# A change to a kernel

A Trainium2 kernel in raw Bass. Each change is traced through the code before it is run; then its result is given, and at the end why.

## The inputs

From the reference program:

~~~python
D_MODEL = 1024
BATCH = 1
SEQ = 128
DEPTH = 1
DEC_BATCH = 1
DEC_SEQ = 512
PAST_LEN = 128
GRID_W = 64
DN_HEADS = 4
DN_DK = 128
DN_DV = 128
DN_WIDTH = DN_HEADS * DN_DV
DN_CHUNK = 64
SHORT_CONV = 3
HY_WIDTH = D_MODEL // 2
HY_SHORT = 3
HY_EMB = 33
HY_FFN = 64
HY_TARGET = 1e-2
HY_FAST_DECAY = 0.3
HY_SLOW_DECAY = 1.5
N_EXPERTS = 16
EC_FACTOR = 2
EXPERT_FF = D_MODEL
N_MOD = 6
ALPHA = (2 * DEPTH) ** 0.25
BETA = (8 * DEPTH) ** -0.25
LN_EPS = 1e-5
RMS_EPS = 1e-6
QKV_WIDTH = 2 * DN_HEADS * DN_DK + DN_WIDTH
IN_SPLITS = (QKV_WIDTH, DN_WIDTH, 2 * DN_HEADS, 2 * DN_HEADS, 3 * HY_WIDTH, 2 * D_MODEL)
N_IN = QKV_WIDTH + DN_WIDTH + 4 * DN_HEADS + 3 * HY_WIDTH + 2 * D_MODEL
kernel_name = 'hybrid_deltanet_hyena_ec_diffusion_step'
~~~

The reference program's inputs, by name, type and shape:

~~~text
x_prompt: float32 [1, 128, 1024]
x_sample: float32 [1, 512, 1024]
state_delta_fwd: float32 [1, 1, 4, 128, 128]
state_delta_bwd: float32 [1, 1, 4, 128, 128]
c: float32 [1, 1024]
c_ctx: float32 [1024]
w_mod: float32 [1, 1024, 6144]
b_mod: float32 [1, 6144]
w_in: float32 [1, 1024, 5648]
conv_a_w: float32 [1, 3, 1536]
a_log: float32 [1, 2, 4]
dt_bias: float32 [1, 2, 4]
gnorm_w: float32 [1, 128]
conv_b_w: float32 [1, 3, 1536]
conv_b_b: float32 [1, 1536]
hy_w1: float32 [1, 33, 64]
hy_b1: float32 [1, 64]
hy_w2: float32 [1, 64, 64]
hy_b2: float32 [1, 64]
hy_w3: float32 [1, 64, 512]
hy_freq: float32 [1, 64]
hy_bias: float32 [1, 512]
w_up_a: float32 [1, 512, 1024]
w_up_b: float32 [1, 512, 1024]
w_out: float32 [1, 1024, 1024]
ln1_g: float32 [1, 1024]
ln1_b: float32 [1, 1024]
w_router: float32 [1, 1024, 16]
w_e_gate: float32 [1, 16, 1024, 1024]
w_e_up: float32 [1, 16, 1024, 1024]
w_e_down: float32 [1, 16, 1024, 1024]
ln2_g: float32 [1, 1024]
ln2_b: float32 [1, 1024]
~~~

## The kernel

This version passes the check below. Parts that the changes do not touch are left out, as marked.

~~~python
from contextlib import ExitStack
import math
import numpy as np
import concourse.bass as bass
from concourse import mybir
F32 = mybir.dt.float32
U32 = mybir.dt.uint32
ALU = mybir.AluOpType
ACT = mybir.ActivationFunctionType
AX = mybir.AxisListType.X
P = 128
D = 1024
KB = D // P
SEQ_S, SEQ_C = 512, 128
TOK = SEQ_S + SEQ_C
NT = TOK // P
ST = SEQ_S // P
HEADS = 4
E = 16
CAP_S, CAP_C = 2 * SEQ_S // E, 2 * SEQ_C // E
ALPHA = 2.0 ** 0.25
HYW = 512
HY_EMB = 33
FREQ_S, FREQ_C = 3 * SEQ_S // 4, 3 * SEQ_C // 4
FT = FREQ_S // P
# ... lines 26 to 31 left out
for _name, _n in (("cond", KB * 2), ("b_mod", 48), ("conv_a", 36), ("conv_b", 36), ("conv_bb", 12), ("skip", 4),
                  ("gnorm", 1), ("a_log", 8), ("dt_bias", 8), ("hy_b1", 1), ("hy_b2", 1), ("hy_freq", 1),
                  ("w_router", KB * 32), ("w_ba", KB * 32), ("hy_w1", 64), ("hy_w2", 64), ("hy_w3", HYW)):
    PK[_name] = (_at, _n)
    _at += _n
# ... lines 37 to 43 stand in the diff
CK_FIRST = CK["tri_f"][0]
CK_N = _at
FEATS_N = TOK + HYW
def filter_features(l):
    f = np.float32
    t = np.linspace(0.0, 1.0, l, dtype=f)[:, None]
    bands = (HY_EMB - 1) // 2
    w = (f(2.0 * math.pi) * np.arange(l, dtype=f) / f(l))[:, None].astype(f)
    ang = (w * np.linspace(1e-4, bands - 1, bands, dtype=f)[None, :]).astype(f)
    return np.concatenate([t, np.cos(ang), -np.sin(ang)], -1).astype(f).T
def constants():
    ck = np.zeros((P, CK_N), np.float32)
    def put(name, v):
        a, n = CK[name]
        ck[:, a:a + n] = np.asarray(v, np.float32).reshape(P, n)
# ... lines 59 to 62 left out
    put("tri_f", up)
    put("tri_b", up.T)
    put("neg_f", np.where(up, 0.0, -1e30))
    put("neg_b", np.where(up.T, 0.0, -1e30))
    lo = np.zeros((P, LEVELS, P))
    for lev in range(LEVELS):
        b = 1 << lev
        same = (i[:, None] // (2 * b)) == (i[None, :] // (2 * b))
        lo[:, lev] = same & ((i[:, None] % (2 * b)) >= b) & ((i[None, :] % (2 * b)) < b)
# ... lines 72 to 78 stand in the diff
    feats = np.zeros((P, FEATS_N), np.float32)
    feats[:HY_EMB, 0:SEQ_S] = filter_features(SEQ_S)
    feats[:HY_EMB, SEQ_S:TOK] = filter_features(SEQ_C)
    deltas = np.abs(np.linspace(math.log(1e-2) / 1.5, math.log(1e-2) / 0.3, HYW, dtype=np.float32))
    feats[:, TOK:] = deltas[None, :]
    def dft(l, nf):
        period = 2 * nf
        ang = 2 * np.pi * ((np.arange(nf) + 0.5)[None, :] * np.arange(l)[:, None] % period) / period
        fwd = np.stack([np.cos(ang), np.sin(ang)], 1)
# ... lines 88 to 112 left out
def build(nc, T, O):
    ctx = ExitStack()
    with ctx:
        def sb(name, cols):
            return ctx.enter_context(nc.sbuf_tensor(name, [P, cols], F32))
        sems = {}
        def sem(name):
            if name not in sems:
                sems[name] = ctx.enter_context(nc.semaphore(name))
            return sems[name]
        SLOT = KB * 512
        ring = sb("ring", 4 * SLOT)
# ... lines 125 to 128 left out
        modT = sb("modT", 96)
        misc = sb("misc", 2700)
        dec = sb("dec", 13 * 40)
        stats = sb("stats", NT * 12 + NT * 2 + NT + 24 + NT * 16)
        bank = [ctx.enter_context(nc.psum_tensor(f"bank{i}", [P, 512], F32)) for i in range(8)]
        def C(name):
            a, n = CK[name]
            return ck[:, a:a + n]
# ... lines 137 to 139 left out
        def reg(a, n):
            return front[:, a:a + n]
        ident, ones = C("ident"), C("ones")
        eps_ln, eps_q, eps_k = (C("eps")[:, i:i + 1] for i in range(3))
        bn = stats[:, 0:NT * 12].rearrange("p (t s) -> p t s", t=NT)
# ... lines 145 to 187 left out
        state = [reg(W0 + 9216 + 512 * r, 512).rearrange("p (h v) -> p h v", h=HEADS) for r in range(2)]
        zT, oG = R[0], R[1]
        sig = reg(W0, 5120).rearrange("p (b t) -> p b t", b=8)
        mixedT = reg(W0 + 5120, 5120).rearrange("p (b t) -> p b t", b=KB)
        uptmp = misc[:, 0:TOK]
        diag = ck[:, CK_FIRST:CK_FIRST + 2048].rearrange("p (c k f) -> p c k f", c=2, k=KB)
        grow = reg(5120, 2048).rearrange("p (c d) -> p c d", c=2)
        lnrow = reg(W0 + 2048, 2048).rearrange("p (j d) -> p j d", j=2)
# ... lines 196 to 232 stand in the diff
        def wslot(s, k=KB):
            return slot(s).rearrange("p (k n) -> p k n", k=k)
        slot_full = [sem(f"slot_full{i}") for i in range(6)]
        w_in = T["w_in"].rearrange("(k p) n -> p k n", p=P)
        w_mod = T["w_mod"].rearrange("(k p) n -> p k n", p=P)
        w_out = T["w_out"].rearrange("(k p) n -> p k n", p=P)
# ... lines 239 to 254 left out
        CH, last_use, fills = {}, [None] * 6, [0] * 6
        loads = []
        for name, s, src, used, value in chunks:
# ... lines 258 to 263 left out
        block = ctx.enter_context(nc.Block())
        @block.sync
        def _(sp):
            sp.dma_start(pk[:, :], T["packed"]).then_inc(sem("loaded"), 16)
            sp.dma_start(feats[0:HY_EMB, 0:TOK], T["const_feats"][0:HY_EMB, 0:TOK]).then_inc(sem("loaded"), 16)
            sp.dma_start(feats[:, TOK:], T["const_feats"][:, TOK:]).then_inc(sem("loaded"), 16)
            sp.dma_start(ck[:, 0:CK_FIRST], T["const_ck"][:, 0:CK_FIRST]).then_inc(sem("loaded"), 16)
            for n, (s, src, before) in enumerate(loads):
                if before:
                    sp.wait_ge(sem(before[0]), before[1])
                dst = slot(s)
                if src.shape[-1] != SLOT:
                    dst = wslot(s, src.shape[1])
                sp.dma_start(dst, src).then_inc(slot_full[s], 16)
                if n == 4:
                    sp.dma_start(h[:, 0:ST, :], T["x_sample"].rearrange("(t p) d -> p t d", p=P)).then_inc(sem("x_in"), 16)
                    sp.dma_start(h[:, ST, :], T["x_prompt"]).then_inc(sem("x_in"), 16)
                    sp.dma_start(posc, T["pos_col"]).then_inc(sem("x_in"), 16)
                    sp.dma_start(posr, T["pos_row"]).then_inc(sem("x_in"), 16)
                if n == 5:
# ... lines 284 to 296 stand in the diff
                        sp.wait_ge(sem("gu_mm"), e * 2 - (1 if s < 2 else 0))
# ... lines 298 to 314 stand in the diff
                for k in range(KB):
                    i = mm(bank[SPREAD_BANKS[which][2 * c + k // 4]][:, P * (k % 4):P * (k % 4) + P], ones,
                           diag[:, c, k, :])
                i.then_inc(sem("spread_mm"), 1)
        def delta_pe(pe, mm):
            tri = (C("tri_f"), C("tri_b"))
# ... lines 321 to 328 left out
            def tile(p, r, src, hh):
                return src[:, hh, P * TILE[r][p]:P * TILE[r][p] + P]
# ... lines 331 to 335 left out
            for p in range(NT):
# ... lines 337 to 340 left out
                for r in range(2):
                    pe.wait_ge(sem(f"dn_LT{r}"), 4 * (p + 1))
                    heads(r, 0, lambda hh, o: pe.transpose(o, dLnT[r][:, hh, :], ident)).then_inc(sem(f"dn_pe{r}"), 1)
                for lev in range(1, LEVELS):
                    for r in range(2):
# ... lines 346 to 350 left out
                        if lev == KT_LEVEL:
                            dve(r, "AT")
                            heads(r, 3, lambda hh, o: pe.transpose(o, tile(p, r, kT, hh), ident)).then_inc(sem(f"dn_pe{r}"), 1)
# ... lines 354 to 388 left out
        def _(pe):
            def mm(out, lhsT, rhs, k=0, n=1):
                return pe.matmul(out, lhsT, rhs, start=(k == 0), stop=(k == n - 1))
            def full(name):
                pe.wait_ge(slot_full[CH[name][0]], CH[name][1])
            def spectrum(table, src, read, per_output):
                for j in range(FT + 1):
# ... lines 396 to 398 left out
                    for out, cs in ((A, 0), (B, 1)):
                        if j < FT:
                            for t in range(ST):
                                at = 2 * FREQ_S * t + FREQ_S * cs + P * j
                                i = mm(out[:, :], table[:, at:at + P], src[:, t, :], t, ST)
                        else:
                            at = 2 * FREQ_S * ST + FREQ_C * cs
                            i = mm(out[0:FREQ_C, :], table[:, at:at + FREQ_C], src[:, ST, :])
                    i.then_inc(sem("spec_mm"), 1)
            def transpose_tokens(src, ready, read):
                for k in range(KB):
# ... lines 410 to 414 left out
                    pe.transpose(bank[k % 2][:, 0:P], src[:, ST, P * k:P * k + P], ident).then_inc(sem(ready), 1)
            pe.wait_ge(sem("loaded"), 64)
            for layer, (w, rows) in enumerate((("hy_w1", HY_EMB), ("hy_w2", 64))):
# ... lines 418 to 421 left out
                mm(bank[2 * layer + 1][0:64, 0:SEQ_C], K(w)[0:rows, :], rhs[0:rows, SEQ_S:TOK]).then_inc(sem("hid_mm"), 1)
# ... lines 423 to 504 left out
            def spread_head(n, v, A, B, spread):
                o = slice(32 * n, 32 * n + 32)
                mm(bank[A][:, :], C("first_row")[o, :], v[o, 0:SEQ_S])
                mm(bank[B][:, 0:SEQ_C], C("first_row")[o, :], v[o, SEQ_S:TOK]).then_inc(sem(spread), 1)
# ... lines 509 to 519 left out
            for cb in range(4):
# ... lines 521 to 525 left out
                for j in range(2):
                    at = 2 * FT * 512 + SEQ_C * j
# ... lines 528 to 569 left out
            pe.wait_ge(sem("dec"), 2)
# ... lines 571 to 574 left out
            pe.wait_ge(sem("dec"), DEC_G)
# ... lines 576 to 579 left out
            mm(bank[2][:, 64:104], ones, d_g).then_inc(sem("gc_mm"), 1)
# ... lines 581 to 585 left out
            pe.wait_ge(sem("dec"), DEC_ALL)
# ... lines 587 to 606 left out
            for half in range(2):
# ... lines 608 to 620 left out
                for b in range(4):
                    n = 4 * half + b
                    if b == 1:
                        pe.wait_ge(sem("zg"), 2 * (12 + 8 * half))
# ... lines 625 to 627 left out
                    for w, src, A, B in (("upa", oG, banks[0], banks[1]), ("upb", ybT, banks[2], banks[3])):
                        for k in range(4):
                            lw = wslot(CH[w][0], 4)[:, k, P * n:P * n + P]
# ... lines 631 to 647 left out
            pe.wait_ge(sem("xn2"), NT)
# ... lines 649 to 658 left out
            for t in range(NT):
                i = pe.transpose(bank[2 if t < ST else 6][:, P * (t % ST):P * (t % ST) + P], lrow[:, P * t:P * t + P], ident)
            i.then_inc(sem("logit_tr"), 1)
            spread_gate(pe, mm, 1)
            pe.wait_ge(sem("probs"), 1)
# ... lines 664 to 762 stand in the diff
            act.wait_ge(sem("loaded"), 64)
            for t in range(NT):
                A(filt[:, t, :], feats[:, TOK:TOK + 512], ACT.Exp, scale=C("offset")[:, t:t + 1]).then_inc(sem("window"), 1)
# ... lines 766 to 769 left out
            A(cond32[:, :, 0:2], K("cond").rearrange("p (k c) -> p k c", k=KB), ACT.Silu).then_inc(sem("cond"), 1)
# ... lines 771 to 773 left out
            for j in range(FT + 1):
                act.wait_ge(sem("spec_mm"), j + 1)
                r = P if j < FT else FREQ_C
                for cs in range(2):
                    A(fspec[0:r, 2 * j + cs, :], bank[4 + 2 * (j % 2) + cs][0:r, :], ACT.Copy).then_inc(sem("fspec"), 1)
# ... lines 779 to 782 left out
            for j in range(2):
                A(filtnorm[:, j, :], bank[1 + j][:, :], ACT.Copy).then_inc(sem("norm_row"), 1)
            act.wait_ge(sem("h"), 2)
            act.dma_start(h_spill.rearrange("p (t d) -> p t d", t=NT), h).then_inc(sem("spilled"), 16)
            def modulate(dst, mm_done, out, sc, sh):
                for k in range(KB):
                    act.wait_ge(sem(mm_done), k + 1)
                    A(dst[:, k, 0:SEQ_S], bank[2 + k % 2][:, :], ACT.Identity, bias=modT[:, sh + k:sh + k + 1],
                      scale=modT[:, sc + k:sc + k + 1]).then_inc(sem(out), 1)
# ... lines 792 to 794 left out
            def tap(n):
# ... lines 796 to 804 left out
                A(d[:, 0:SEQ_S], bank[n % 2][:, :], ACT.Identity, bias=bias, scale=w).then_inc(sem("tap"), 1)
                A(d[:, SEQ_S:TOK], bank[2 + n % 2][:, 0:SEQ_C], ACT.Identity, bias=bias, scale=w).then_inc(sem("tap"), 1)
            def silu(n):
                act.wait_ge(sem("conv"), 4 * (n + 1))
                d = conv_dst[n][:, n % 4, :]
                A(d, d, ACT.Silu).then_inc(sem("qkv_act"), 1)
            def mod_rows(n):
# ... lines 812 to 814 left out
                A(modrow, bank[6][:, :], ACT.Copy).then_inc(sem("mod_row"), 1)
# ... lines 816 to 819 left out
            for t in range(NT):
                act.wait_ge(sem("uutok_mm"), t + 1)
                A(uuTok[:, t, :], bank[4 + t % 2][:, :], ACT.Copy).then_inc(sem("uutok"), 1)
# ... lines 823 to 830 left out
            def root(v, mm_done, count_, out, **kw):
                act.wait_ge(sem(mm_done), count_)
                A(v[:, 0:SEQ_S], bank[4][:, :], ACT.Sqrt, **kw).then_inc(sem(out), 1)
                A(v[:, SEQ_S:TOK], bank[5][:, 0:SEQ_C], ACT.Sqrt, **kw).then_inc(sem(out), 1)
# ... lines 835 to 869 left out
            act.wait_ge(sem("dec"), 2)
            A(d_tmp.rearrange("p (t x) -> p t x", t=NT), ba[:, :, 0:8], ACT.Exp, scale=-1.0).then_inc(sem("dec_act"), 1)
            A(d_expa[:, 0:8], K("a_log"), ACT.Exp).then_inc(sem("dec_act"), 1)
            act.wait_ge(sem("dec"), DEC_NEG)
# ... lines 874 to 876 left out
            for t in range(NT):
                act.wait_ge(sem("vtok_mm"), t + 1)
                A(vtok[:, t, :], bank[(0, 3)[t % 2]][:, :], ACT.Copy).then_inc(sem("vtok"), 1)
            act.wait_ge(sem("dec"), DEC_GC)
# ... lines 881 to 886 left out
            for p in range(NT):
# ... lines 888 to 891 left out
                if p == 0:
                    act.wait_ge(sem("qk_normal"), 16)
                    act.wait_ge(sem("inv_mm"), 4)
                    for r, name in enumerate(("state_delta_fwd", "state_delta_bwd")):
                        act.dma_start(state[r], T[name].rearrange("h k v -> k h v")).then_inc(sem("state_in"), 16)
# ... lines 897 to 903 left out
                for lev in range(1, LEVELS):
                    for r in range(2):
                        pe_(r, f"W{lev}")
                        A(dW[r], bank4(r, 0), ACT.Copy).then_inc(sem(f"dn_act{r}"), 1)
# ... lines 908 to 915 left out
                for r in range(2):
                    pe_(r, "WT")
                    A(dWT[r], bank4(r, 3), ACT.Copy).then_inc(sem(f"dn_act{r}"), 1)
# ... lines 919 to 924 left out
            def gate(n, f, dst):
                act.wait_ge(sem("proj_mm"), n + 1)
                A(dst[:, 0:SEQ_S], bank[n % 2][:, :], f).then_inc(sem("zg"), 1)
                A(dst[:, SEQ_S:TOK], bank[2 + n % 2][:, 0:SEQ_C], f).then_inc(sem("zg"), 1)
# ... lines 929 to 953 left out
            for j, w in enumerate(("ln1_g", "ln1_b")):
                act.dma_start(lnrow[:, j, :], T[w].to_broadcast([P, D])).then_inc(sem("ln1_in"), 16)
            for t in range(NT):
                for j in range(2):
                    act.wait_ge(sem("moments1"), 2 * t + j + 1)
                    A(rstd[:, t:t + 1], mv[:, t, 1:2], ACT.Sqrt, bias=eps_ln).then_inc(sem("root1"), 1)
            modulate(u2T, "xn2T_mm", "u2T", 32, 24)
# ... lines 961 to 999 stand in the diff
            class Stage:
                def __init__(self, name):
                    self.sem, self.n = sem(name), 0
                def add(self, ins):
                    ins.then_inc(self.sem, 1)
                    self.n += 1
                def settle(self):
                    dve.wait_ge(self.sem, self.n)
            dve.wait_ge(sem("loaded"), 64)
            V.memset(misc[:, 2432:2688], 0.0).then_inc(sem("cond"), 1)
# ... lines 1010 to 1038 left out
            bs, ms = Stage("bn"), Stage("moments")
# ... lines 1040 to 1067 left out
            src = bank[7][:, :].rearrange("p (i j x) -> p j i x", i=4, j=4)
# ... lines 1069 to 1073 left out
            def modulate_prompt(dst, mm_done, out, sc, sh):
                for k in range(KB):
                    dve.wait_ge(sem(mm_done), k + 1)
                    V.tensor_scalar(dst[:, k, SEQ_S:TOK], bank[k % 2][:, 0:SEQ_C], modT[:, 48 + sc + k:48 + sc + k + 1],
                                    modT[:, 48 + sh + k:48 + sh + k + 1], ALU.mult, ALU.add).then_inc(sem(out), 1)
# ... lines 1079 to 1203 left out
            ds, pre_E, pre_LT, os_ = ([Stage(f"{v}{r}") for r in range(2)] for v in ("dn_dve", "dn_E", "dn_LT", "dn_o"))
# ... lines 1205 to 1313 left out
            def diagonals(block):
                for c in range(2):
                    for k in range(KB):
                        at = 48 * c + block + k
# ... lines 1318 to 1320 left out
            for n in range(KB):
                if n == 4:
                    for c in range(2):
                        dve.wait_ge(sem("spread_mm"), c + 1)
                        for j in range(2):
                            V.tensor_copy(grow[:, c, 512 * j:512 * j + 512], bank[SPREAD_BANKS[0][2 * c + j]][:, :]).then_inc(sem("gate_row"), 1)
# ... lines 1327 to 1348 left out
            def residual(t, j, src, tmp, gate_, read, out):
                c = slice(512 * j, 512 * j + 512)
                read.add(V.tensor_tensor(tmp[:, c], src[:, :], gate_[:, c], ALU.mult))
                read.settle()
                out.add(V.scalar_tensor_tensor(h[:, t, c], h[:, t, c], ALPHA, tmp[:, c], ALU.mult, ALU.add))
                out.settle()
                bs.add(V.bn_stats(bn[:, t, 6 * j:6 * j + 6], h[:, t, c]))
            def affine_norm(t, stage, root, nroot, out, rows_in, rows):
                bs.settle()
                stage.add(V.bn_aggr(mv[:, t, :], bn[:, t, :]))
                stage.settle()
                dve.wait_ge(sem(rows_in), 32)
                out.add(V.scalar_tensor_tensor(h[:, t, :], h[:, t, :], mv[:, t, 0:1], rows[:, 0, :], ALU.subtract, ALU.mult))
                dve.wait_ge(sem(root), nroot)
                rs.add(V.reciprocal(rstd[:, t:t + 1], rstd[:, t:t + 1]))
                rs.settle()
                out.settle()
# ... lines 1366 to 1378 left out
            V.tensor_copy(lrow[:, SEQ_S:TOK], bank[5][:, 0:SEQ_C]).then_inc(sem("logit_row"), 1)
            dve.wait_ge(sem("logit_tr"), 1)
            s = Stage("logits")
            for b, t0, t1 in ((2, 0, ST), (6, ST, NT)):
                s.add(V.tensor_reduce(logit[:, t0:t1, :], bank[b][:, 0:P * (t1 - t0)].rearrange("p (t j x) -> p t x j", j=4, x=32)[:, :, 0:E],
                                      AX, ALU.add))
            s.settle()
# ... lines 1386 to 1392 stand in the diff
            s.add(V.reciprocal(rsum, rsum))
            s.settle()
            V.tensor_tensor(probs[:, :, 0:E], probs[:, :, 0:E], rsum.unsqueeze(2).to_broadcast([P, NT, E]), ALU.mult) \
                .then_inc(sem("probs"), 1)
            s = Stage("topk")
            dve.wait_ge(sem("prob_tr"), 1)
# ... lines 1399 to 1475 stand in the diff
    for name, k in named:
        n += k
        out[name] = n
# ... lines 1479 to 1484 left out
DVE, DVE_N = steps(("MU", 2), ("PM0", 2), ("P0", 0), *[v for lev in range(1, LEVELS) for v in
                   (*(((f"PM{lev}", 1),) if lev < LEVELS - 1 else ()), (f"P{lev}", 1),
                    *((("AT", 1),) if lev == 1 else ()), *((("QG", 1),) if lev == 2 else ()))], ("VN", 4))
TILE = ((0, 1, 2, 3, 4), (3, 2, 1, 0, 4))
MOD_TRANSPOSE = {3: 1, 7: 2, 11: 3, 15: 4, 19: 5}
# ... lines 1490 to 1497 stand in the diff
    from concourse.bass_utils import run_bass_kernel_spmd as _run
    nc = _bacc.Bacc("TRN2", target_bir_lowering=False, num_devices=1)
    arr = {k: np.ascontiguousarray(v) for k, v in inputs.items()}
# ... lines 1501 to 1503 left out
    for k in ("ln1_g", "ln1_b", "ln2_g", "ln2_b"):
        arrays[k] = arr[k]
    pk = np.zeros((P, PK_N), np.float32)
    def put(name, v):
        a, n = PK[name]
        v = v.reshape(v.shape[0], -1)
        pk[0:v.shape[0], a:a + v.shape[1]] = v
    def blocks(v, n):
# ... lines 1512 to 1519 left out
    put("a_log", np.tile(arr["a_log"].reshape(1, 8), (P, 1)))
    put("dt_bias", np.tile(arr["dt_bias"].reshape(1, 8), (P, 1)))
# ... lines 1522 to 1536 left out
    T = {k: nc.dram_tensor(k + "_dram", v.shape, F32, kind="ExternalInput").ap() for k, v in arrays.items()}
# ... lines 1538 to 1543 left out
~~~

## The check

Each version is built for the chip and then run in the instruction-level simulator with its race detector on. The run must end, and the outputs must be finite and agree with the reference within bounds. A version can fail by a data race, a semaphore race, a deadlock, NaN or inf, wrong values, a read of memory that it has not written, or a refusal by the build. The simulator fills memory that was never written with NaN and refuses most reads of bytes that still belong to an earlier tile. The race detector takes semaphore waits and drains, with what follows from them, as order. Queue order serves between TensorE's matmuls and transposes, except in the row-tile case below; on another engine it does not order a compute instruction's write after an earlier compute instruction's read, whatever the distance. It also counts as data races, when nothing orders them, two engines on one PSUM bank and 32-partition quadrant, reads included; two matmuls from different row tiles of one tiling mode into one bank and quadrant; and two Pool instructions in which different Q7 cores both read or both write the same 16 partitions, the cores being counted from each operand's start partition. A wait on an engine's compute instruction covers its earlier compute instructions. Most reads of SBUF or PSUM bytes last written under another tensor's name are refused, padding included.

## Change 1, to the kernel above

~~~diff
--- before.py
+++ after.py
@@ -37,7 +37,7 @@
 PK_N = _at
 CK = {}
 _at = 0
-for _name, _n in (("ident", P), ("ones", P), ("eps", 4), ("offset", NT), ("iota", CAP_S), ("first_row", P), ("tri_f", P), ("tri_b", P),
+for _name, _n in (("ident", P), ("ones", P), ("eps", 4), ("offset", NT), ("lane_row", P), ("first_row", P), ("tri_f", P), ("tri_b", P),
                   ("neg_f", P), ("neg_b", P), ("mask_lo", LEVELS * P), ("mask_up", LEVELS * P)):
     CK[_name] = (_at, _n)
     _at += _n
@@ -72,7 +72,8 @@
     put("mask_lo", lo)
     put("mask_up", lo.transpose(2, 1, 0))
     put("first_row", (i % 32 == 0)[:, None] * np.ones(P))
-    put("iota", np.tile(np.arange(CAP_S), (P, 1)))
+    quarter_of, lane = i // 32, i % 32
+    put("lane_row", np.tile(np.where(lane < CAP_C, quarter_of, 4 * TOK + CAP_C * quarter_of + lane - CAP_C), (P, 1)))
     put("eps", np.tile([1e-5, 128e-6, 1e-6, 0.0], (P, 1)))
     off = np.concatenate([np.abs(np.arange(l) - l // 2) / (l // 2) for l in (SEQ_S, SEQ_C)])
     put("offset", -off.reshape(NT, P).T)
@@ -196,37 +197,34 @@
         otmp = reg(10240, 2048).rearrange("p (j d) -> p j d", j=2)
         xn2 = reg(0, 5120).rearrange("p (t d) -> p t d", t=NT)
         u2T = reg(5120, 5120).rearrange("p (k t) -> p k t", k=KB)
-        GA = reg(13312, ST * E * CAP_S).rearrange("p (t c) -> p t c", t=ST)
-        GAc = reg(13312 + ST * E * CAP_S, E * CAP_C)
         EW = 18432
-        rrow, mask, count = (reg(EW + 2048 + TOK * i, TOK)[0:16, :] for i in range(3))
+        rrow = reg(EW + 2048, TOK)[0:16, :]
         lrow = reg(EW, TOK)
         logit = reg(EW + TOK, NT * E).rearrange("p (t e) -> p t e", t=NT)
-        top8 = reg(EW + 2048 + 3 * TOK, 8)[0:16, :]
-        g2row = misc[:, 640:2688].rearrange("p (c d) -> p c d", c=2)
-        probs = dec[:, 0:85].rearrange("p (t e) -> p t e", t=NT)
-        slots = dec[:, 85:170].rearrange("p (t e) -> p t e", t=NT)
+        probs = dec[:, 0:80].rearrange("p (t e) -> p t e", t=NT)
         rmax, rsum = dec[:, 170:175], dec[:, 175:180]
+        CAP = CAP_S + CAP_C
+        top_value = misc[0:16, 640:720]
+        top_index = misc[0:16, 720:800].bitcast(U32)
+        top_token = misc[0:16, 800:880]
+        lane_rows = misc[0:16, 880:1136].rearrange("p (c l) -> p c l", c=2)
+        lane_aff = misc[0:16, 1136:1392].rearrange("p (c l) -> p c l", c=2)
+        gather_row = misc[:, 1392:1408].bitcast(U32)
+        add_row = misc[:, 1408:1440].bitcast(U32).rearrange("p (c e) -> p c e", c=2)
+        aff = misc[:, 1440:1472].rearrange("p (c e) -> p c e", c=2)
+        g2s, g2c = misc[:, 1472:1984], misc[:, 1984:2240]
         def ew(a, n, groups=0):
             v = reg(EW + a, n)
             return v.rearrange("p (g c) -> p g c", g=groups) if groups else v
-        xs, xsc = ew(0, 512), ew(512, 256)
+        xg = reg(13312, D)
         xsT, xcT = ew(768, 512, 8), ew(1280, 256, 8)
-        sil, silc = ew(1536, 512), ew(2048, 256)
+        sil, silc = ew(1536, 512), reg(14336, 256)
         hd, hdc = ew(2304, 512), ew(2816, 256)
         hdT, hdcT = ew(3072, 512, 8), ew(3584, 256, 8)
         ys, ysc = ew(3840, 512), ew(4352, 256)
-        Gs = misc[:, 0:256].rearrange("p (t c) -> p t c", t=ST)
-        Gc = misc[:, 256:288]
-        PAIRS = E * CAP_S // P
-        ysAll = ring[:, 0:PAIRS * D].rearrange("p (j d) -> p j d", j=PAIRS)
-        yscAll = ring[:, 2 * SLOT:2 * SLOT + 2 * D].rearrange("p (j d) -> p j d", j=2)
-        ln2row = ring[:, 2 * SLOT + 2 * D:3 * SLOT].rearrange("p (j d) -> p j d", j=2)
-        CT = ring[:, 3 * SLOT:4 * SLOT].rearrange("p (j t) -> p j t", j=PAIRS)
-        CTc = reg(11264, 256).rearrange("p (j t) -> p j t", j=2)
-        ytmp = reg(5120, 2048).rearrange("p (j d) -> p j d", j=2)
-        ys_dram = nc.dram_tensor("ys_dram", [E * CAP_S, D], F32, kind="Internal").ap()
-        ysc_dram = nc.dram_tensor("ysc_dram", [E * CAP_C, D], F32, kind="Internal").ap()
+        ln2row = reg(0, 2048).rearrange("p (j d) -> p j d", j=2)
+        u_dram = nc.dram_tensor("u_dram", [TOK, D], F32, kind="Internal").ap()
+        y_dram = nc.dram_tensor("y_dram", [TOK + CAP_C, D], F32, kind="Internal").ap()
         h_spill = nc.dram_tensor("h_spill", [P, NT * D], F32, kind="Internal").ap()
         def slot(s):
             return ring[:, s * SLOT:(s + 1) * SLOT] if s < 4 else reg(5120 + (s - 4) * SLOT, SLOT)
@@ -284,13 +282,16 @@
                     sp.dma_start(ck[:, CK_FIRST:], T["const_ck"][:, CK_FIRST:]).then_inc(sem("loaded_delta"), 16)
             w_e = [T[w].rearrange("e (k p) n -> p (e k) n", p=P) for w in ("w_e_gate", "w_e_up", "w_e_down")]
             def load(e, s):
-                src = w_e[s // 2][:, bass.ds(e * KB, KB), 512 * (s % 2):512 * (s % 2) + 512]
-                sp.dma_start(wslot(s), src).then_inc(slot_full[s], 16)
+                src = w_e[s // 2][:, bass.ds(e * KB + 4 * (s % 2), 4), :]
+                sp.dma_start(wslot(s, 4), src).then_inc(slot_full[s], 16)
             for s in range(6):
                 sp.wait_ge(sem(last_use[s][0]), last_use[s][1])
                 if s == 4:
                     sp.wait_ge(sem("router_mm"), 1)
                 load(0, s)
+            sp.wait_ge(sem("u_out"), 16 * NT)
+            sp.dma_start(ln2row[:, 0, :], T["ln2_g"].to_broadcast([P, D])).then_inc(sem("ln2_in"), 16)
+            sp.dma_start(ln2row[:, 1, :], T["ln2_b"].to_broadcast([P, D])).then_inc(sem("ln2_in"), 16)
             with sp.Fori(1, E) as e:
                 for s in range(6):
                     if s < 4:
@@ -298,17 +299,9 @@
                     else:
                         sp.wait_ge(sem("down_mm"), e)
                     load(e, s)
-            sp.wait_ge(sem("gu_mm"), 2 * E)
-            sp.dma_start(ln2row[:, 0, :], T["ln2_g"].to_broadcast([P, D])).then_inc(sem("ln2_in"), 16)
-            sp.dma_start(ln2row[:, 1, :], T["ln2_b"].to_broadcast([P, D])).then_inc(sem("ln2_in"), 16)
-            ys_rows = ys_dram.rearrange("(j p) d -> p j d", p=P)
-            ysc_rows = ysc_dram.rearrange("(j p) d -> p j d", p=P)
-            sp.wait_ge(sem("ys"), 2 * E - 1)
-            sp.dma_start(ysAll[:, 0:PAIRS - 1, :], ys_rows[:, 0:PAIRS - 1, :]).then_inc(sem("ys_back"), 16)
-            sp.dma_start(yscAll[:, 0, :], ysc_rows[:, 0, :]).then_inc(sem("ys_back"), 16)
-            sp.wait_ge(sem("ys_out"), 96 * E + 1)
-            sp.dma_start(ysAll[:, PAIRS - 1, :], ys_rows[:, PAIRS - 1, :]).then_inc(sem("ys_last"), 16)
-            sp.dma_start(yscAll[:, 1, :], ysc_rows[:, 1, :]).then_inc(sem("ys_last"), 16)
+            sp.wait_ge(sem("added"), 32 * E + 1)
+            for t in range(NT):
+                sp.dma_start(h[:, t, :], y_dram[P * t:P * t + P, :]).then_inc(sem(f"y_back{t}"), 16)
         def spread_gate(pe, mm, which):
             for c in range(2):
                 pe.wait_ge(sem("diag"), 16 * which + KB * (c + 1))
@@ -664,99 +657,56 @@
             for t in range(NT):
                 i = pe.transpose(bank[6 + t // 4][0:16, P * (t % 4):P * (t % 4) + P], probs[:, t, 0:E], ident)
             i.then_inc(sem("prob_tr"), 1)
-            pe.wait_ge(sem("slot_row"), 1)
-            for t in range(NT):
-                i = pe.transpose(bank[5][:, 16 * t:16 * t + 16], rrow[:, P * t:P * t + P], ident[0:16, 0:16])
-            i.then_inc(sem("slot_tr"), 1)
-            def gather(n):
-                pe.wait_ge(sem("onehot"), 5 * n + 5)
-                for t in range(ST):
-                    for half in range(2):
-                        mm(bank[3][64 * half:64 * half + 64, :], Gs[:, t, :], xn2[:, t, 512 * half:512 * half + 512], t, ST)
-                for q in range(4):
-                    i = mm(bank[4][32 * q:32 * q + 32, 0:256], Gc, xn2[:, ST, 256 * q:256 * q + 256])
-                i.then_inc(sem("gather_mm"), 1)
-            def gather_transpose(n):
-                pe.wait_ge(sem("gathered"), 2 * n + 2)
-                for j in range(4):
-                    pe.transpose(bank[3][:, P * j:P * j + P], xs[:, P * j:P * j + P], ident)
-                for j in range(2):
-                    i = pe.transpose(bank[4][:, P * j:P * j + P], xsc[:, P * j:P * j + P], ident)
+            pe.wait_ge(sem("token_row"), 1)
+            pe.transpose(bank[5][0:CAP, 0:E], top_token, ident[0:E, 0:E]).then_inc(sem("token_tr"), 1)
+            pe.wait_ge(sem("lane_row"), 1)
+            for c in range(2):
+                pe.transpose(bank[5][:, E * (1 + c):E * (2 + c)], lane_rows[:, c, :], ident[0:E, 0:E])
+                i = pe.transpose(bank[5][:, E * (3 + c):E * (4 + c)], lane_aff[:, c, :], ident[0:E, 0:E])
+            i.then_inc(sem("lane_tr"), 1)
+            def gathered_transpose(n):
+                pe.wait_ge(sem("gathered"), 16 * n + 16)
+                for k in range(KB):
+                    i = pe.transpose(bank[3 + k // 4][:, CAP * (k % 4):CAP * (k % 4) + CAP], xg[0:CAP, P * k:P * k + P], ident[0:CAP, 0:CAP])
                 i.then_inc(sem("xT_mm"), 1)
-            pe.wait_ge(sem("g2row"), 4)
-            pe.wait_ge(sem("slots"), 2)
-            gather(0)
-            gather_transpose(0)
+            pe.wait_ge(sem("g2row"), 6)
+            gathered_transpose(0)
+            pe.wait_ge(sem("lane_rows"), 2)
             with pe.Fori(0, E) as e:
-                pe.wait_ge(sem("xT"), e * 4 + 4)
-                for which, out, outc in ((0, bank[0], bank[2][:, 0:256]), (1, bank[1], bank[5][:, 256:512])):
-                    if which:
-                        pe.wait_ge(sem("ys"), e * 2 + 1)
-                    for half in range(2):
-                        pe.wait_ge(slot_full[2 * which + half], e * 16 + (16 * fills[2 * which + half] + 16))
+                def weights(s):
+                    pe.wait_ge(slot_full[s], e * 16 + (16 * fills[s] + 16))
+                def sample(out, xT, s):
                     for k in range(KB):
+                        if k % 4 == 0:
+                            weights(s + k // 4)
                         for half in range(2):
-                            mm(out[64 * half:64 * half + 64, :], xsT[:, k, :], wslot(2 * which + half)[:, k, :], k, KB)
+                            i = mm(out[64 * half:64 * half + 64, :], xT[:, k, :], wslot(s + k // 4, 4)[:, k % 4, 512 * half:512 * half + 512], k, KB)
+                    return i
+                def prompt(out, xT, s):
                     for k in range(KB):
                         for q in range(4):
-                            i = mm(outc[32 * q:32 * q + 32, :], xcT[:, k, :],
-                                   wslot(2 * which + q // 2)[:, k, 256 * (q % 2):256 * (q % 2) + 256], k, KB)
-                    i.then_inc(sem("gu_mm"), 1)
-                gather(e + 1)
-                pe.wait_ge(sem("hid_e"), e * 2 + 2)
+                            i = mm(out[32 * q:32 * q + 32, :], xT[:, k, :], wslot(s + k // 4, 4)[:, k % 4, 256 * q:256 * q + 256], k, KB)
+                    return i
+                pe.wait_ge(sem("xT"), e * 6 + 6)
+                sample(bank[0], xsT, 0).then_inc(sem("gate_mm"), 1)
+                prompt(bank[2][:, 0:256], xcT, 0).then_inc(sem("gu_mm"), 1)
+                sample(bank[1], xsT, 2).then_inc(sem("up_e_mm"), 1)
+                prompt(bank[5][:, 256:512], xcT, 2).then_inc(sem("gu_mm"), 1)
+                pe.wait_ge(sem("hid_e"), e * 2 + 1)
                 for j in range(4):
                     i = pe.transpose(bank[6][:, P * j:P * j + P], hd[:, P * j:P * j + P], ident)
                 i.then_inc(sem("hidT_mm"), 1)
+                gathered_transpose(e + 1)
+                pe.wait_ge(sem("hid_e"), e * 2 + 2)
                 for j in range(2):
                     i = pe.transpose(bank[2][:, 256 + P * j:256 + P * j + P], hdc[:, P * j:P * j + P], ident)
                 i.then_inc(sem("hidT_mm"), 1)
-                gather_transpose(e + 1)
                 pe.wait_ge(sem("hidT"), e + 1)
-                for half in range(2):
-                    pe.wait_ge(slot_full[4 + half], e * 16 + (16 * fills[4 + half] + 16))
-                for k in range(KB):
-                    for half in range(2):
-                        mm(bank[7][64 * half:64 * half + 64, :], hdT[:, k, :], wslot(4 + half)[:, k, :], k, KB)
+                pe.wait_ge(sem("ys"), e + 1)
+                sample(bank[7], hdT, 4).then_inc(sem("down_s_mm"), 1)
                 pe.wait_ge(sem("hidTc"), e + 1)
-                for k in range(KB):
-                    for q in range(4):
-                        i = mm(bank[5][32 * q:32 * q + 32, 0:256], hdcT[:, k, :],
-                               wslot(4 + q // 2)[:, k, 256 * (q % 2):256 * (q % 2) + 256], k, KB)
-                i.then_inc(sem("down_mm"), 1)
-            pe.wait_ge(sem("weighted"), 5 * E)
-            for j in range(PAIRS):
-                if j >= 4:
-                    pe.wait_ge(sem("ct"), j - 3)
-                for t in range(ST):
-                    i = pe.transpose(bank[(0, 1, 2, 6)[j % 4]][:, P * t:P * t + P], GA[:, t, P * j:P * j + P], ident)
-                i.then_inc(sem("ct_mm"), 1)
-            pe.wait_ge(sem("ct"), PAIRS - 3)
-            for j in range(2):
-                i = pe.transpose(bank[0][:, P * j:P * j + P], GAc[:, P * j:P * j + P], ident)
-            i.then_inc(sem("ct_mm"), 1)
-            pe.wait_ge(sem("ct"), PAIRS)
-            pe.wait_ge(sem("xT"), 4 * E + 4)
-            pe.wait_ge(sem("ys_back"), 32)
-            for n, t in enumerate(SCATTER_ORDER):
-                kn = PAIRS if t < ST else 2
-                if n == 1:
-                    pe.wait_ge(sem("ct"), PAIRS + 1)
-                    pe.wait_ge(sem("ys"), 2 * E + 1)
-                if n == len(SCATTER_ORDER) - 1:
-                    pe.wait_ge(sem("y_read"), 2)
-                steps_ = [(k, half) for k in range(kn) for half in range(2)] if n == 0 else \
-                         [(k, half) for half in range(2) for k in range(kn)]
-                for k, half in steps_:
-                    if n == 0 and k == kn - 1 and half == 0:
-                        pe.wait_ge(sem("ys_last"), 32)
-                    cut = slice(512 * half, 512 * half + 512)
-                    if t < ST:
-                        lw, rhs = CT[:, k, P * t:P * t + P], ysAll[:, k, cut]
-                    else:
-                        lw, rhs = CTc[:, k, :], yscAll[:, k, cut]
-                    i = mm(bank[SCATTER_BANKS[n][half]][:, :], lw, rhs, k, kn)
-                    if k == kn - 1:
-                        i.then_inc(sem("y_mm"), 1)
+                pe.wait_ge(sem("ysc"), e + 1)
+                prompt(bank[5][:, 0:256], hdcT, 4).then_inc(sem("down_mm"), 1)
         @block.scalar
         def _(act):
             A = nc.scalar.activation
@@ -961,39 +911,57 @@
             act.wait_ge(sem("logits"), 4)
             lg = probs[:, :, 0:E]
             A(lg, lg, ACT.Exp).then_inc(sem("exp_logits"), 1)
-            for c in range(2):
-                act.wait_ge(sem("spread_mm"), 2 + c + 1)
-                for j in range(2):
-                    A(g2row[:, c, 512 * j:512 * j + 512], bank[SPREAD_BANKS[1][2 * c + j]][:, :], ACT.Copy).then_inc(sem("g2row"), 1)
-            def copy_gathered(n):
-                act.wait_ge(sem("gather_mm"), n + 1)
-                A(xs, bank[3][:, :], ACT.Copy).then_inc(sem("gathered"), 1)
-                A(xsc, bank[4][:, 0:256], ACT.Copy).then_inc(sem("gathered"), 1)
-            copy_gathered(0)
+            act.wait_ge(sem("spread_mm"), 4)
+            for half in range(2):
+                r = slice(64 * half, 64 * half + 64)
+                A(g2s[r, :], bank[SPREAD_BANKS[1][half]][r, :], ACT.Copy).then_inc(sem("g2row"), 1)
+            for q in range(4):
+                r = slice(32 * q, 32 * q + 32)
+                A(g2c[r, :], bank[SPREAD_BANKS[1][2 + q // 2]][r, 256 * (q % 2):256 * (q % 2) + 256], ACT.Copy).then_inc(sem("g2row"), 1)
+            act.wait_ge(sem("xn2"), NT)
+            for t in range(NT):
+                A(h[:, t, :], h[:, t, :], ACT.Copy, scale=ALPHA).then_inc(sem("scaled"), 1)
             with act.Fori(0, E) as e:
+                act.wait_ge(sem("gate_mm"), e + 1)
+                A(sil, bank[0][:, :], ACT.Silu).then_inc(sem("sil"), 1)
                 act.wait_ge(sem("gu_mm"), e * 2 + 1)
-                A(sil, bank[0][:, :], ACT.Silu).then_inc(sem("sil"), 1)
                 A(silc, bank[2][:, 0:256], ACT.Silu).then_inc(sem("sil"), 1)
-                copy_gathered(e + 1)
                 act.wait_ge(sem("hidT_mm"), e * 2 + 1)
                 A(hdT.rearrange("p (h j) s -> p h j s", h=2), by_block(6, 0, 64, 4), ACT.Copy).then_inc(sem("hidT"), 1)
-                act.wait_ge(sem("down_mm"), e + 1)
-                act.wait_ge(sem("ys_out"), e * 96 + 1)
-                A(ys, bank[7][:, :], ACT.Copy).then_inc(sem("ys"), 1)
-                A(ysc, bank[5][:, 0:256], ACT.Copy).then_inc(sem("ys"), 1)
-                act.wait_ge(sem("ys"), e * 2 + 3)
-                for half in range(2):
-                    act.dma_start(ys_dram[bass.ds(e * CAP_S, CAP_S), 512 * half:512 * half + 512],
-                                  ys[64 * half:64 * half + 64, :]).then_inc(sem("ys_out"), 16)
-                for q in range(4):
-                    act.dma_start(ysc_dram[bass.ds(e * CAP_C, CAP_C), 256 * q:256 * q + 256],
-                                  ysc[32 * q:32 * q + CAP_C, :]).then_inc(sem("ys_out"), 16)
-            for n, t in enumerate(SCATTER_ORDER):
-                act.wait_ge(sem("moments2"), n + 1)
+            for t in range(NT):
+                act.wait_ge(sem("moments2"), t + 1)
                 A(rstd[:, t:t + 1], mv[:, t, 1:2], ACT.Sqrt, bias=eps_ln).then_inc(sem("root2"), 1)
-                act.wait_ge(sem("y"), n + 1)
+                act.wait_ge(sem("y"), t + 1)
                 act.dma_start(O[1][P * t:P * t + P, :] if t < ST else O[0], h[:, t, :]).then_inc(sem("out_done"), 16)
             act.wait_ge(sem("out_done"), 16 * (2 + NT))
+        @block.gpsimd
+        def _(pool):
+            for t in range(NT):
+                pool.wait_ge(sem("xn2"), t + 1)
+                pool.dma_start(u_dram[P * t:P * t + P, :], xn2[:, t, :]).then_inc(sem("u_out"), 16)
+            pool.wait_ge(sem("u_out"), 16 * NT)
+            def gather(n):
+                pool.indirect_dma_start(xg[0:CAP, :], None, u_dram,
+                                        bass.IndirectOffsetOnAxis(ap=gather_row[0:CAP, n:n + 1], axis=0)).then_inc(sem("gathered"), 16)
+            pool.wait_ge(sem("gather_row"), 1)
+            gather(0)
+            for t in range(NT):
+                pool.wait_ge(sem("scaled"), t + 1)
+                pool.dma_start(y_dram[P * t:P * t + P, :], h[:, t, :]).then_inc(sem("y_start"), 16)
+            pool.wait_ge(sem("y_start"), 16 * NT)
+            pool.wait_ge(sem("lane_rows"), 2)
+            y_halves = y_dram.rearrange("t (j d) -> (t j) d", j=2)
+            y_quarters = y_dram.rearrange("t (j d) -> (t j) d", j=4)
+            for e in range(E):
+                pool.wait_ge(sem("xT_mm"), e + 1)
+                gather(min(e + 1, E - 1))
+                pool.wait_ge(sem("ys"), e + 2)
+                pool.wait_ge(sem("added"), 32 * e + 1)
+                pool.indirect_dma_start(y_halves, bass.IndirectOffsetOnAxis(ap=add_row[:, 0, e:e + 1], axis=0), ys, None,
+                                        compute_op=ALU.add).then_inc(sem("added"), 16)
+                pool.wait_ge(sem("ysc"), e + 2)
+                pool.indirect_dma_start(y_quarters, bass.IndirectOffsetOnAxis(ap=add_row[:, 1, e:e + 1], axis=0), ysc, None,
+                                        compute_op=ALU.add).then_inc(sem("added"), 16)
         @block.vector
         def _(dve):
             V = nc.vector
@@ -1386,7 +1354,6 @@
             s.add(V.tensor_reduce(rmax, logit, AX, ALU.max))
             s.settle()
             s.add(V.tensor_tensor(probs[:, :, 0:E], logit, rmax.unsqueeze(2).to_broadcast([P, NT, E]), ALU.subtract))
-            s.add(V.memset(probs[:, :, E:E + 1], 0.0))
             dve.wait_ge(sem("exp_logits"), 1)
             s.add(V.tensor_reduce(rsum, probs[:, :, 0:E], AX, ALU.add))
             s.settle()
@@ -1399,77 +1366,81 @@
             s.add(V.tensor_copy(rrow[:, 0:SEQ_S], bank[6][0:16, :]))
             s.add(V.tensor_copy(rrow[:, SEQ_S:TOK], bank[7][0:16, 0:SEQ_C]))
             s.settle()
-            for a, l, rounds in ((0, SEQ_S, CAP_S // 8), (SEQ_S, SEQ_C, CAP_C // 8)):
-                for _r in range(rounds):
-                    s.add(V.max(top8, rrow[:, a:a + l]))
+            for a, l, at, rounds in ((0, SEQ_S, 0, CAP_S // 8), (SEQ_S, SEQ_C, CAP_S, CAP_C // 8)):
+                row = rrow[:, a:a + l]
+                for r in range(rounds):
+                    eight = slice(at + 8 * r, at + 8 * r + 8)
+                    s.add(V.max(top_value[:, eight], row))
                     s.settle()
-                    s.add(V.match_replace(rrow[:, a:a + l], top8, rrow[:, a:a + l], -1.0))
+                    s.add(V.max_index(top_index[:, eight], top_value[:, eight], row))
+                    s.add(V.match_replace(row, top_value[:, eight], row, -1.0))
                     s.settle()
-            s.add(V.tensor_scalar(mask, rrow, 0.0, None, ALU.is_lt))
-            s.settle()
-            for a, l in ((0, SEQ_S), (SEQ_S, SEQ_C)):
-                s.add(V.tensor_tensor_scan(count[:, a:a + l], mask[:, a:a + l], mask[:, a:a + l], 0.0, ALU.add, ALU.max))
-            s.settle()
-            s.add(V.tensor_tensor(count, count, mask, ALU.mult))
-            s.settle()
-            V.tensor_scalar(rrow, count, -1.0, None, ALU.add).then_inc(sem("slot_row"), 1)
-            dve.wait_ge(sem("slot_tr"), 1)
-            V.tensor_copy(slots[:, :, 0:E], bank[5][:, 0:80].rearrange("p (t e) -> p t e", t=NT)).then_inc(sem("slots"), 1)
-            V.memset(slots[:, :, E:E + 1], -1.0).then_inc(sem("slots"), 1)
+            s.add(V.tensor_copy(top_token[:, 0:CAP_S], top_index[:, 0:CAP_S]))
+            s.add(V.tensor_copy(top_token[:, CAP_S:CAP], top_index[:, CAP_S:CAP]))
+            s.settle()
+            s.add(V.tensor_scalar(top_token[:, CAP_S:CAP], top_token[:, CAP_S:CAP], float(SEQ_S), None, ALU.add))
+            s.settle()
+            V.engine_nop().then_inc(sem("token_row"), 1)
             V.engine_nop().then_inc(sem("ys"), 1)
-            V.engine_nop().then_inc(sem("ys_out"), 1)
-            dve.wait_ge(sem("slots"), 2)
-            def col(v, t, n):
-                return v[:, t, bass.ds(n, 1)]
-            def onehot(n):
-                for t in range(ST):
-                    V.tensor_scalar(Gs[:, t, :], C("iota"), col(slots, t, n), None, ALU.is_equal).then_inc(sem("onehot"), 1)
-                V.tensor_scalar(Gc, C("iota")[:, 0:32], col(slots, ST, n), None, ALU.is_equal).then_inc(sem("onehot"), 1)
+            V.engine_nop().then_inc(sem("ysc"), 1)
+            V.engine_nop().then_inc(sem("added"), 1)
+            for half in range(2):
+                c = slice(64 * half, 64 * half + 64)
+                s.add(V.tensor_scalar(lane_rows[:, 0, c], top_token[:, 0:CAP_S], 2.0, float(half), ALU.mult, ALU.add))
+                s.add(V.tensor_copy(lane_aff[:, 0, c], top_value[:, 0:CAP_S]))
+            s.add(V.tensor_copy(lane_rows[:, 1, :], C("lane_row")[0:16, :]))
+            s.add(V.memset(lane_aff[:, 1, :], 0.0))
+            s.settle()
+            by_lane = [v[:, 1, :].rearrange("p (q l) -> p q l", q=4)[:, :, 0:CAP_C] for v in (lane_rows, lane_aff)]
+            prompt_lanes = [v[:, CAP_S:CAP].unsqueeze(1).to_broadcast([16, 4, CAP_C]) for v in (top_token, top_value)]
+            s.add(V.scalar_tensor_tensor(by_lane[0], prompt_lanes[0], 4.0, by_lane[0], ALU.mult, ALU.add))
+            s.add(V.tensor_copy(by_lane[1], prompt_lanes[1]))
+            s.settle()
+            V.engine_nop().then_inc(sem("lane_row"), 1)
+            dve.wait_ge(sem("token_tr"), 1)
+            V.tensor_copy(gather_row[0:CAP, :], bank[5][0:CAP, 0:E]).then_inc(sem("gather_row"), 1)
+            s.add(V.memset(xcT, 0.0))
+            s.settle()
+            dve.wait_ge(sem("lane_tr"), 1)
+            V.tensor_copy(add_row, bank[5][:, E:3 * E].rearrange("p (c e) -> p c e", c=2)).then_inc(sem("lane_rows"), 1)
+            V.tensor_copy(aff, bank[5][:, 3 * E:5 * E].rearrange("p (c e) -> p c e", c=2)).then_inc(sem("lane_rows"), 1)
+            dve.wait_ge(sem("lane_rows"), 2)
+            dve.wait_ge(sem("g2row"), 6)
             def xT(n):
+                def by_mod(c, block, width):
+                    return modT[:, 48 * c + block:48 * c + block + KB].unsqueeze(2).to_broadcast([P, KB, width])
                 dve.wait_ge(sem("xT_mm"), n + 1)
-                for stage, op in ((0, ALU.mult), (1, ALU.add)):
-                    if stage:
-                        dve.wait_ge(sem("xT"), n * 4 + 2)
-                    for c, (dst, b, blocks, width, halves) in enumerate(((xsT, 3, 4, CAP_S, 2), (xcT, 4, 2, 32, 4))):
-                        src = dst if stage else bank[b][:, 0:P * blocks].rearrange("p (j h s) -> p h j s", j=blocks, s=width)
-                        if stage:
-                            src = src.rearrange("p (h j) s -> p h j s", h=halves)
-                        m = modT[:, 48 * c + (24 if stage else 32):48 * c + (32 if stage else 40)]
-                        m = m.rearrange("p (h j) -> p h j", h=halves).unsqueeze(3).to_broadcast([P, halves, blocks, width])
-                        V.tensor_tensor(dst.rearrange("p (h j) s -> p h j s", h=halves), src, m, op).then_inc(sem("xT"), 1)
-            onehot(0)
+                for c, (dst, a, width) in enumerate(((xsT, 0, CAP_S), (xcT, CAP_S, CAP_C))):
+                    for j in range(2):
+                        src = bank[3 + j][:, 0:4 * CAP].rearrange("p (k s) -> p k s", k=4)[:, :, a:a + width]
+                        V.tensor_tensor(dst[:, 4 * j:4 * j + 4, 0:width], src, by_mod(c, 32, width)[:, 4 * j:4 * j + 4, :], ALU.mult) \
+                            .then_inc(sem("xT"), 1)
+                dve.wait_ge(sem("xT"), n * 6 + 4)
+                for c, (dst, width) in enumerate(((xsT, CAP_S), (xcT, CAP_C))):
+                    V.tensor_tensor(dst[:, :, 0:width], dst[:, :, 0:width], by_mod(c, 24, width), ALU.add).then_inc(sem("xT"), 1)
             xT(0)
             with dve.Fori(0, E) as e:
-                dve.wait_ge(sem("gather_mm"), e + 1)
-                dve.wait_ge(sem("onehot"), e * 5 + 5)
-                onehot(e + 1)
-                for t in range(ST):
-                    V.tensor_scalar(GA[:, t, bass.ds(e * CAP_S, CAP_S)], C("iota"), col(slots, t, e), col(probs, t, e),
-                                    ALU.is_equal, ALU.mult).then_inc(sem("weighted"), 1)
-                V.tensor_scalar(GAc[:, bass.ds(e * CAP_C, CAP_C)], C("iota")[:, 0:CAP_C], col(slots, ST, e), col(probs, ST, e),
-                                ALU.is_equal, ALU.mult).then_inc(sem("weighted"), 1)
+                dve.wait_ge(sem("sil"), e * 2 + 1)
+                dve.wait_ge(sem("up_e_mm"), e + 1)
+                V.tensor_tensor(hd, bank[1][:, :], sil, ALU.mult).then_inc(sem("hid_e"), 1)
                 dve.wait_ge(sem("sil"), e * 2 + 2)
                 dve.wait_ge(sem("gu_mm"), e * 2 + 2)
-                V.tensor_tensor(hd, bank[1][:, :], sil, ALU.mult).then_inc(sem("hid_e"), 1)
                 V.tensor_tensor(hdc, bank[5][:, 256:512], silc, ALU.mult).then_inc(sem("hid_e"), 1)
                 dve.wait_ge(sem("hidT_mm"), e * 2 + 2)
                 V.tensor_copy(hdcT.rearrange("p (h j) s -> p h j s", h=4), by_block(2, 256, 32, 2)).then_inc(sem("hidTc"), 1)
                 xT(e + 1)
-            for j in range(PAIRS + 1):
-                dve.wait_ge(sem("ct_mm"), j + 1)
-                if j < PAIRS:
-                    V.tensor_copy(CT[:, j, :], bank[(0, 1, 2, 6)[j % 4]][:, :]).then_inc(sem("ct"), 1)
-                else:
-                    V.tensor_copy(CTc, bank[0][:, 0:2 * P].rearrange("p (j t) -> p j t", j=2)).then_inc(sem("ct"), 1)
+                dve.wait_ge(sem("down_s_mm"), e + 1)
+                dve.wait_ge(sem("added"), e * 32 + 1)
+                V.scalar_tensor_tensor(ys, bank[7][:, :], aff[:, 0, bass.ds(e, 1)], g2s, ALU.mult, ALU.mult).then_inc(sem("ys"), 1)
+                dve.wait_ge(sem("down_mm"), e + 1)
+                V.scalar_tensor_tensor(ysc, bank[5][:, 0:256], aff[:, 1, bass.ds(e, 1)], g2c, ALU.mult, ALU.mult).then_inc(sem("ysc"), 1)
             s = Stage("resid2")
-            m2, yr = Stage("moments2"), Stage("y_read")
-            dve.wait_ge(sem("g2row"), 4)
-            for n, t in enumerate(SCATTER_ORDER):
-                c = 0 if t < ST else 1
+            m2 = Stage("moments2")
+            for t in range(NT):
+                dve.wait_ge(sem(f"y_back{t}"), 16)
                 for j in range(2):
-                    dve.wait_ge(sem("y_mm"), 2 * n + j + 1)
-                    residual(t, j, bank[SCATTER_BANKS[n][j]], ytmp[:, n % 2, :], g2row[:, c, :], yr, s)
-                affine_norm(t, m2, "root2", n + 1, s, "ln2_in", ln2row)
+                    bs.add(V.bn_stats(bn[:, t, 6 * j:6 * j + 6], h[:, t, 512 * j:512 * j + 512]))
+                affine_norm(t, m2, "root2", t + 1, s, "ln2_in", ln2row)
                 V.scalar_tensor_tensor(h[:, t, :], h[:, t, :], rstd[:, t:t + 1], ln2row[:, 1, :], ALU.mult, ALU.add).then_inc(sem("y"), 1)
 def steps(*named):
     out, n = {}, 0
@@ -1490,8 +1461,6 @@
 DEC_NEG, DEC_G, DEC_GC, DEC_ALL = 6, 11, 15, 16
 HY_BLOCK = (4, 5, 6, 7, 8, 9, 10, 11, 0, 1, 2, 3)
 SPREAD_BANKS = ((4, 5, 6, 7), (0, 1, 3, 4))
-SCATTER_ORDER = (0, 4, 1, 2, 3)
-SCATTER_BANKS = ((3, 4), (0, 1), (2, 6), (5, 7), (3, 4))
 _INS = ["w_mod", "w_in", "w_up_a", "w_up_b", "w_out", "w_e_gate", "w_e_up", "w_e_down"]
 def kernel(**inputs):
     import concourse.bacc as _bacc
~~~

### Trace

1. Hunks in order.
 - Constants: `iota` becomes `lane_row`, P columns wide.
 - Layout: `GA`, `Gs`, `CT` and `ysAll` go. `top_value`, `top_index`, `lane_rows`, `add_row`, `aff`, `g2s`, `g2c` appear in `misc`. `xg` is `reg(13312, D)` and `silc` is `reg(14336,256)`. `u_dram` and `y_dram` are new.
 - SP: weight slots are cut by k instead of by columns; `ln2row` loads early; `h` reloads from `y_dram`.
 - PE: gather matmuls are replaced by transposes of `xg`. The expert loop is reordered, with new semaphores `gate_mm`, `up_e_mm`, `down_s_mm`, `ysc`. The scatter is removed.
 - ACT: half rows of `g2s` and quarter rows of `g2c`, `h` scaled by ALPHA, no `ys` copies.
 - Pool: new block with plain, gather and accumulating DMAs.
 - DVE: `max_index` in top-k, lane tables, new `xT`, and `ys`/`ysc` read straight from PSUM. `SCATTER_*` goes.

2. Constants. CAP_S = 1024/16 = 64, CAP_C = 256/16 = 16, CAP = 80. The spare lanes of `lane_row` run from 4*640 + 0 to 2560 + 48 + 15 = 2623. `y_dram` has 656 rows, hence 2624 quarter rows. In bounds, and the 64 spare rows are distinct, so no index repeats within one add.

3. Layout. Slots 4 and 5 cover reg 5120 to 13312, `xg` 13312 to 14336, `silc` 14336 to 14592; EW starts at 18432. `xsT` is EW+768 to 1280, `xcT` to 1536, `sil` to 2048, `hd` 2304 to 2816. `hd` overlaps `rrow` (2048 to 2688), but `rrow` is last used in top-k, settled on DVE before `hd`. `misc` ends at 2240 of 2700. No clash is visible.

4. SP. `load` takes four k-blocks at `e*KB + 4*(s%2)`, 4*1024 = 4096 columns, one slot. PE reads `wslot(s + k//4, 4)[:, k % 4, ...]`, which matches. `ln2row` overwrites `xn2` at reg 0 after `u_out` reaches 80; `router_mm` was awaited earlier on SP, so the PE reads are past. Closed.

5. Gather counts. Pool issues gather(0) and one per e, 17 in all. PE waits `16*n+16` for n = 0..16, last 272 = 17*16. Pool overwrites `xg` only after `xT_mm >= e+1`. Consistent.

6. `xT`. Six increments per call. The first wait is n*6+4 and PE waits 6e+6. For e=0 it is 6, for e=15 it is 96. DVE's xT(e+1) overwrites `xsT` after `xT_mm` e+2, which PE raises after expert e's up matmuls. Ordered.

7. Top-k. Is the row protected between its readers and its in-place writer? The lines are `s.add(V.max_index(top_index[:, eight], top_value[:, eight], row))` and then `s.add(V.match_replace(row, top_value[:, eight], row, -1.0))`. `V.max` is followed by `s.settle()`, but no settle stands between these two. In trip r=0 `max_index` reads `rrow[:, 0:512]` and `match_replace` writes the same 512 columns; so it goes through r=7, and again twice for the prompt's 128 columns. Under the check, queue order on VectorE does not order a write after an earlier read. The settle after `match_replace` comes too late for that pair. The old code had only `V.max`, settled, before `match_replace`. This is a write after read that nothing orders, on every trip and every schedule.

8. Bank 5. The removed PE block had `if which: pe.wait_ge(sem("ys"), e * 2 + 1)` before the up matmuls into `bank[5][:, 256:512]`. Which wait replaces it? In trip e PE runs: wait `xT` 6e+6, `sample(bank[0])`, `prompt(bank[2])`, `sample(bank[1])`, `prompt(bank[5][:, 256:512])`. The wait `ysc >= e+1` appears only later, before the down prompt.
 On DVE in trip 0 the order is hd, hdc, hdcT, xT(1), `ys`, `ysc`. `ysc` reads `bank[5][:, 0:256]` after `down_mm` 1. PE in trip 1 needs `xT` 12, which xT(1) meets before `ysc` is issued. The slot waits lead to SP loads that wait on `gu_mm` for slots 0 to 3, and not on `ysc`. So the up-prompt write of expert 1 and DVE's read of expert 0 share bank 5 and all four quadrants with no order. The Trainium skill's PSUM page says a different address in one bank and quadrant still collides. In a middle trip, say e=7, DVE's `ys` first waits `added >= 225`, a DMA round trip, so the read can be late. After the last trip no further up prompt follows.

9. Banks 2, 6, 7. ACT's `silc` read of bank 2 precedes the hdc transposes through `sil`, `hid_e`. DVE's `hdcT` read precedes the next gate prompt through `hidTc`. Bank 7 is guarded by `ys >= e+1` before `sample(bank[7], hdT, 4)`; the nop supplies the first 1. These close.

10. Pool adds. The nop raises `added` to 1 and the adds are meant to raise it by 32 per expert; the wait `32*e+1` is written to take in both earlier adds. The two adds of one expert touch sample rows (halves below 1024) and rows from 2048, so they are disjoint. The spare rows 640 to 655 of `y_dram` are never written before the accumulate reads them. That is a possible never-written read, but it comes after top-k and the spare rows do not reach an output.

11. Indices. `top_token` has 16 partitions and 80 columns and transposes to bank 5 [80, 16], then converts to U32 in `gather_row`. The prompt part adds 512. Sample half rows are 2*token + half, prompt quarter rows 4*token + quarter. The values are right.

12. Weighing. Indices and shapes hold. Step 7 is a same-engine write after read without a settle, certain on every schedule and met in the router before the experts. Step 8 is a PSUM bank conflict between PE and DVE from expert 1 on, caused by the moved wait. The unwritten spare rows of step 10 come later than step 7. The forecast is a data race, seen first between `max_index` and `match_replace` on `rrow`, with bank 5 as a second.

Verdict before the run: it fails with a data race (chance of passing: 6 in 100).

### Result

The version failed with a data race.

~~~text
PsumBankConflict: PSUM bank conflict (core 0): PE WRITE(bank5) and the earlier DVE READ(bank5) both use PSUM bank 5, partitions 0-31, and nothing orders them: the earlier instruction is DVE instruction #825 and engine PE is only synchronized with DVE instructions through #824.
Prior Instruction I-5766 : DVE TensorCopy wait:S[token_tr]>=1 out=[dt.uint32@misc_set+1392:[[2700, 80], [1, 16]]] in=[dt.float32@bank5_set:[[512, 80], [1, 16]]]  update:S[gather_row]++1
Current Instruction I-3169 :  PE Matmult wait:S[lane_row]>=1 out=[dt.float32@bank5_set+16:[[512, 128], [1, 16]]] in=[dt.float32@ck_set:[[2825, 16], [1, 16]], dt.float32@misc_set+880:[[2700, 16], [1, 128]]] start_tensor_calc=True stop_tensor_calc=True is_transpose=True tile_size=(32, 128) tile_position=(0, 0) 
~~~

## Why change 1 failed

Another version passed the same check. Against the failing version (the hunks that bear on the fault; 4 others are left out):

~~~diff
--- before.py
+++ after.py
@@ -658,7 +658,7 @@
                 i = pe.transpose(bank[6 + t // 4][0:16, P * (t % 4):P * (t % 4) + P], probs[:, t, 0:E], ident)
             i.then_inc(sem("prob_tr"), 1)
             pe.wait_ge(sem("token_row"), 1)
-            pe.transpose(bank[5][0:CAP, 0:E], top_token, ident[0:E, 0:E]).then_inc(sem("token_tr"), 1)
+            pe.transpose(bank[7][0:CAP, 0:E], top_token, ident[0:E, 0:E]).then_inc(sem("token_tr"), 1)
             pe.wait_ge(sem("lane_row"), 1)
             for c in range(2):
                 pe.transpose(bank[5][:, E * (1 + c):E * (2 + c)], lane_rows[:, c, :], ident[0:E, 0:E])
@@ -691,6 +691,7 @@
                 sample(bank[0], xsT, 0).then_inc(sem("gate_mm"), 1)
                 prompt(bank[2][:, 0:256], xcT, 0).then_inc(sem("gu_mm"), 1)
                 sample(bank[1], xsT, 2).then_inc(sem("up_e_mm"), 1)
+                pe.wait_ge(sem("ysc"), e + 1)
                 prompt(bank[5][:, 256:512], xcT, 2).then_inc(sem("gu_mm"), 1)
                 pe.wait_ge(sem("hid_e"), e * 2 + 1)
                 for j in range(4):
@@ -705,7 +706,6 @@
                 pe.wait_ge(sem("ys"), e + 1)
                 sample(bank[7], hdT, 4).then_inc(sem("down_s_mm"), 1)
                 pe.wait_ge(sem("hidTc"), e + 1)
-                pe.wait_ge(sem("ysc"), e + 1)
                 prompt(bank[5][:, 0:256], hdcT, 4).then_inc(sem("down_mm"), 1)
         @block.scalar
         def _(act):
@@ -1398,7 +1400,7 @@
             s.settle()
             V.engine_nop().then_inc(sem("lane_row"), 1)
             dve.wait_ge(sem("token_tr"), 1)
-            V.tensor_copy(gather_row[0:CAP, :], bank[5][0:CAP, 0:E]).then_inc(sem("gather_row"), 1)
+            V.tensor_copy(gather_row[0:CAP, :], bank[7][0:CAP, 0:E]).then_inc(sem("gather_row"), 1)
             s.add(V.memset(xcT, 0.0))
             s.settle()
             dve.wait_ge(sem("lane_tr"), 1)
~~~

The DVE block raises `lane_row` with `V.engine_nop().then_inc(sem("lane_row"), 1)`. Only then does it run `dve.wait_ge(sem("token_tr"), 1)` and copy `bank[5][0:CAP, 0:E]` into `gather_row`.

After the `token_tr` transpose, PE waits only for `lane_row`, then transposes `lane_rows` into `bank[5][:, E * (1 + c):E * (2 + c)]`. For c = 0 that is columns 16 to 31, the `bank5_set+16` of the message. The copy reads columns 0 to 15 on 80 partitions, so the columns differ but bank 5 and its first three quadrants are shared.

PE is synchronised through #824, likely the nop, and the copy is #825. Nothing orders the pair. The deciding rule, given by the check and by the PSUM page of the Trainium skill, is that two engines must not use one bank and quadrant together, disjoint columns included.

The repair sends the token transpose to `bank[7]` and reads `gather_row` from there. This cures it: bank 7's earlier reads into `rrow` were settled, and its next write is the down matmul, which depends on the gather.

A chip could be harmed too, where the two overlap in time: the skill's page reports that such overlaps raise an error and that colliding reads return wrong data. On a chip this version was not run.

The trace in hindsight. The outcome was reached by a wrong cause: steps 7 and 12 decided it on `rrow`, while the reported pair is the `gather_row` copy and the lane transposes in bank 5.

Step 12 is false in "seen first between `max_index` and `match_replace`": the top-k comes earlier, yet the run stopped on bank 5. Step 7's "on every schedule" is not confirmed: the run reported another pair, and four hunks of the passing version are left out, so it is not shown whether that version keeps both lines without a settle. The chip is not settled either.

Step 8 named another bank 5 fault, in the expert loop, which the run did not reach. The passing version removes it by waiting `ysc` before the up prompt. Step 11 met the `top_token` transpose without checking its bank. Whether step 10's unwritten rows would fail is not shown: the run stopped before the adds, and the left-out hunks may write those rows.

To carry over. When two small transposes share a PSUM bank and a semaphore releases the second, check that the other engine's read of the first comes before that semaphore's increment, even where the columns are disjoint.
